# A change to a kernel

A Trainium2 kernel in Tile. Each change is traced through the code before it is run; then its result is given, and at the end why.

## The inputs

From the reference program:

~~~python
D_MODEL = 1024
BATCH = 1
SEQ = 1024
DEPTH = 2
GRID_W = 64
CTX_LEN = 256
N_EVEN = (DEPTH + 1) // 2
N_ODD = DEPTH // 2
EPS = 1e-6
RWKV_HEAD = 64
RWKV_HEADS = (3 * D_MODEL // 4) // RWKV_HEAD
RWKV_W = RWKV_HEADS * RWKV_HEAD
LORA_W = 64
LORA_A = 64
FOUR_GROUPS = 4
FOUR_W = D_MODEL - RWKV_W
FOUR_GROUP_W = FOUR_W // FOUR_GROUPS
MIX_W = RWKV_W + FOUR_W
N_SHIFT = 3 * RWKV_W + 2 * LORA_W + 2 * LORA_A
EVEN_IN = N_SHIFT + RWKV_W + 2 * FOUR_W
RWKV_GN_EPS = 64e-5
RET_HEADS = 8
RET_HEAD = D_MODEL // RET_HEADS
RET_W = RET_HEADS * RET_HEAD
ODD_IN = 4 * RET_W
RET_CHUNK = 128
ROPE_BASE = 10000.0
kernel_name = "hybrid_rwkv7_fnet_retention_dit"
_drawn_inputs = setup_inputs
def setup_inputs(seed: int = 0) -> dict:
    key = jax.random.key(seed)
    ks = jax.random.split(key, 24)
    f32 = jnp.float32
    nrm = lambda k, shape, s: jax.random.normal(k, shape, f32) * s
    D = D_MODEL
    gam = 1.0 - 2.0 ** (-5.0 - jnp.arange(RET_HEADS, dtype=f32))
    return {
        'x': nrm(ks[0], (BATCH, SEQ, D), 1.0),
        'c': nrm(ks[1], (BATCH, D), 1.0),
        'ctx': nrm(ks[2], (BATCH, CTX_LEN, D), 1.0),
        'c_ctx': nrm(ks[3], (D,), 1.0),
        'ada_w': nrm(ks[4], (DEPTH, D, 3 * D), D ** -0.5),
        'ada_b': nrm(ks[5], (DEPTH, 3 * D), 0.02),
        'norm_pre': 1.0 + nrm(ks[6], (DEPTH, D), 0.05),
        'norm_post': 1.0 + nrm(ks[7], (DEPTH, D), 0.05),
        'ev_w_in': nrm(ks[8], (N_EVEN, D, EVEN_IN), D ** -0.5),
        'ev_mu': jax.random.uniform(ks[9], (N_EVEN, N_SHIFT), f32),
        'ev_w0': jax.random.uniform(ks[10], (N_EVEN, 2, RWKV_W), f32, -4.0, 0.5),
        'ev_w2': nrm(ks[11], (N_EVEN, 2, LORA_W, RWKV_W), 0.1 * LORA_W ** -0.5),
        'ev_a0': nrm(ks[12], (N_EVEN, 2, RWKV_W), 0.5),
        'ev_a2': nrm(ks[13], (N_EVEN, 2, LORA_A, RWKV_W), 0.1 * LORA_A ** -0.5),
        'ev_k_k': 0.85 + nrm(ks[14], (N_EVEN, RWKV_W), 0.05),
        'ev_k_a': 1.0 + nrm(ks[15], (N_EVEN, RWKV_W), 0.05),
        'ev_r_k': nrm(ks[16], (N_EVEN, RWKV_HEADS, RWKV_HEAD), 0.1),
        'ev_lnx_g': 1.0 + nrm(ks[17], (N_EVEN, RWKV_W), 0.05),
        'ev_lnx_b': nrm(ks[18], (N_EVEN, RWKV_W), 0.02),
        'ev_w_out': nrm(ks[19], (N_EVEN, MIX_W, D), MIX_W ** -0.5),
        'od_w_in': nrm(ks[20], (N_ODD, D, ODD_IN), D ** -0.5),
        'od_decay_logit': (jnp.log(gam) - jnp.log1p(-gam)) + nrm(ks[21], (N_ODD, 2, RET_HEADS), 0.1),
        'od_w_out': nrm(ks[22], (N_ODD, RET_W, D), RET_W ** -0.5),
    }
def setup_inputs(seed=0):
    import zlib
    import numpy as np
    out = dict(_drawn_inputs(seed))
    spreads = {}
    factors = {'ev_w2': 4.58, 'ev_lnx_b': 4.288}
    for name, (base, spread) in spreads.items():
        noise = np.random.default_rng([zlib.crc32(name.encode()), seed]).standard_normal(out[name].shape)
        drawn = base * np.exp(spread * noise) if base else spread * noise
        out[name] = __import__('jax').numpy.asarray(drawn.astype(out[name].dtype))
    for name, factor in factors.items():
        out[name] = (out[name] * factor).astype(out[name].dtype)
    return out
~~~

## The kernel

This version passes the check below. Parts that the changes do not touch are left out, as marked.

~~~python
import math
from contextlib import ExitStack
import numpy as np
import concourse.bacc as bacc
import concourse.bass as bass
import concourse.tile as tile
from concourse import mybir
from concourse.bass_utils import run_bass_kernel_spmd
F32 = mybir.dt.float32
F32R = mybir.dt.float32r
AF = mybir.ActivationFunctionType
ALU = mybir.AluOpType
AX = mybir.AxisListType
PSUM = bass.MemoryType.PSUM
DRAM = bass.MemoryType.DRAM
CDEC = math.exp(-0.5)
T = 1280
BL = [(0, 256), (256, 512), (768, 512)]
EW = 3
NQ = 0
# ... lines 21 to 37 stand in the diff
KF2 = 5
RPL = {2:"l1",3:"b4 t",4:"l1",5:"T l1",6:"S l2",7:"l1 k4"}
AP = ()
KP = ()
VPL = {0:"B",2:"l2",3:"l2",4:"l2 q o0",5:"u",6:"o1 p"}
LPL = {0:"o0",1:"u",2:"o1 p",6:"b4"}
# ... lines 44 to 58 stand in the diff
TT = 1
TS = 7
RW = (2,1,1,1)
def host_consts():
    f = np.float32
    c = {}
    t = np.arange(128)
    c["ident"] = np.eye(128)
    same = (t[:, None] // 64) == (t[None, :] // 64)
    s = np.arange(64)
    a = s[:, None] < s[None, :]
    r = s[:, None] <= s[None, :]
# ... lines 71 to 79 left out
    c["mscan"] = np.broadcast_to((np.arange(384) % 64 != 0)[None], (128, 384))
# ... lines 81 to 104 left out
    inv = f(10000.0) ** (-np.arange(0, 64, 2, dtype=f) / f(64))
    ang = (rc[:, :, None] * inv.astype(f)).reshape(1024, 64).T.astype(np.float64)
# ... lines 107 to 110 left out
    c["xpos"] = np.broadcast_to(np.stack([t + 1, 128 - t], 0)[None], (128, 2, 128))
    c["zpos"] = np.concatenate([np.broadcast_to(127 - t[:, None], (128, 8)), np.broadcast_to(t[:, None], (128, 8))], 1)
# ... lines 113 to 148 left out
def pieces(d, p0, n):
# ... lines 150 to 153 left out
    if p0 < 256:
        m = min(n, 256 - p0)
        out.append((0, m, 256 - p0 - m))
    if m < n:
        out.append((m, n - m, 1536 - p0 - n))
# ... lines 159 to 168 left out
def load_consts(g, names, pool):
    nc = g.nc
    for n in names:
        ap = g.I[n]
        t = pool.tile(list(ap.shape), F32, name=n)
        nc.sync.dma_start(t, ap)
        g.K[n] = t
def setup(g, es):
    nc, tc = g.nc, g.tc
    cp = es.enter_context(tc.tile_pool(name="cp", bufs=1, reuse_waits="tile"))
    g.cp = cp
    es.enter_context(tc.manual_schedule())
# ... lines 181 to 193 left out
def derived(g):
# ... lines 195 to 197 left out
    def sl(n):
        nonlocal o
# ... lines 200 to 216 left out
    nc.vector.tensor_tensor(out=muc, in0=g.col("mu").unsqueeze(1).broadcast_to([128, 6, 20]),
                            in1=g.K["cls"].unsqueeze(2).broadcast_to([128, 6, 20]), op=ALU.mult)
# ... lines 219 to 233 left out
class LateAda:
    def __init__(self, g, pool):
        self.g, self.pool, self.todo, self.ld = g, pool, list(range(16)), []
        ada_sides(g, pool)
    def load(self, s, buf):
        n = self.todo.pop(0)
        self.g.nc.sync.dma_start(buf, self.g.I["ada_w"][1].rearrange("(k p) f -> p k f", p=128)[:, :, 128 * n : 128 * n + 128])
        self.ld.append((s, n, buf))
# ... lines 242 to 245 left out
        for f, (_, _, aw) in enumerate(ld):
# ... lines 247 to 260 left out
        for nm, src in (("adbb", g.I["ada_b"][l : l + 1, 2048 + f0 : 2048 + f0 + 256]), ("adnb", g.I["npost"][l : l + 1, f0 : f0 + 256])):
# ... lines 262 to 268 left out
    pa = pp.tile([128, 512], F32, tag="gen", name=f"pada{l}_{n}")
# ... lines 270 to 275 left out
def ada_columns(g, l, at, ap, pc):
# ... lines 277 to 282 left out
    dst = (g.shc, g.scc)[which][:, l, k0 : k0 + n, :]
# ... lines 284 to 287 left out
def ada_second(g, ld, ap, sp, pp):
    nc = g.nc
    mm = nc.tensor.matmul
    l, n = ld[:2]
    if n < 8:
        ada_columns(g, l, (n // 4, 2 * (n % 4)), ap, pp.tile([128, 512], F32, tag="gen", name=f"padc{l}_{n}"))
# ... lines 294 to 297 left out
            pg = pp.tile([128, 512], F32, tag="gen", name=f"padg{l}_{n}_{s}")
# ... lines 299 to 310 left out
        pt = pp.tile([128, 512], F32, tag="gen", name=f"ptr{name}_{k}")
# ... lines 312 to 316 left out
def split_T(g, pts, c0, l, s, hh, hl, sp):
    nc = g.nc
    for k in range(0, 8, 2):
# ... lines 320 to 325 left out
        eng = nc.gpsimd if k % 4 else nc.vector
        eng.tensor_tensor(out=ld, in0=hv, in1=hd.bitcast(F32), op=ALU.subtract)
class Ada:
    def __init__(self, g, es):
        self.g = g
        self.wp = es.enter_context(g.tc.tile_pool(name="awp", bufs=1, reuse_waits="tile"))
        self.sp = es.enter_context(g.tc.tile_pool(name="sp0", bufs=1, reuse_waits="tile"))
# ... lines 333 to 339 left out
        for _ in range(n):
# ... lines 341 to 345 left out
def front(g, A, load, split, steps):
    nc, tc = g.nc, g.tc
    hh, hl = g.hh, g.hl
    with ExitStack() as es:
        xp = es.enter_context(tc.tile_pool(name="xp", bufs=1, reuse_waits="tile"))
# ... lines 351 to 391 left out
        def modulate(i):
# ... lines 393 to 397 left out
            for k in (2 * i, 2 * i + 1):
                eng = nc.gpsimd if k % 2 == 0 else nc.vector
# ... lines 400 to 450 left out
        for i, (st, mv) in enumerate(((wh, g.hh), (wh, g.hl), (wl, g.hh))):
# ... lines 452 to 477 left out
def gate_tile(g, ps, ft):
    nc = g.nc
    pc, pl = ps
    dst = g.D["G"][6 + ft - 28] if ft >= 28 else g.D["G"][ft - 20]
# ... lines 482 to 494 left out
        for i, (st, mv) in enumerate(((wh, g.hh), (wh, g.hl), (wl, g.hh))):
# ... lines 496 to 519 left out
def fourier(g, i, fT):
    nc, fp, K = g.nc, g.fp, g.K
    mm, vt, gt_ = nc.tensor.matmul, nc.vector.tensor_tensor, nc.gpsimd
# ... lines 523 to 549 left out
        pt = g.gen.tile([128, 512], F32, tag="gen", name=f"pf{nm}")
        for j, (src, m) in enumerate(parts):
# ... lines 552 to 565 left out
    pt = g.gen.tile([128, 512], F32, tag="gen", name=f"pfc{i}")
# ... lines 567 to 571 left out
        pt = g.gen.tile([128, 512], F32, tag="gen", name=f"pfl{i}_{par}")
# ... lines 573 to 579 left out
class Pair:
# ... lines 581 to 610 left out
    def norm(self):
        g, p, nc = self.g, self.p, self.g.nc
        pn = g.gen.tile([128, 512], F32, tag="gen", name=f"pn{p}")
        for j in range(10):
            nc.tensor.matmul(pn[:, 2 * j : 2 * j + 2], lhsT=self.sq[:, 128 * j : 128 * j + 128], rhs=g.K["selh"], start=True, stop=True)
        self.rn = g.sm.tile([128, 20], F32, tag="rn", name=f"rn{p}")
        nc.vector.tensor_scalar(out=self.rn, in0=pn[:, :20], scalar1=1e-24, scalar2=None, op0=ALU.max)
        nc.gpsimd.tensor_tensor(out=self.rn, in0=self.rn, in1=g.K["mhalf"].broadcast_to([128, 20]), op=ALU.pow)
    def values(self):
# ... lines 620 to 622 left out
            pv = g.gen.tile([128, 512], F32, tag="gen", name=f"pvt{p}_{t0}")
# ... lines 624 to 627 left out
        for e in range(2):
            src = vt[64 * e : 64 * e + 64]
            dst = g.D["VT"][p // 2].rearrange("t (s e) x f -> e t s x f", e=2)
# ... lines 631 to 641 left out
        for src, w, wh, dst, bias in ((g.WL[d], g.LW["w2"], self.wh[0], sgd, g.w0h), (g.AL[d], g.LW["a2"], self.wh[1], thd, g.a0h)):
            for b0, bn in BL:
                pa = g.gen.tile([128, 512], F32, tag="gen", name=f"pa{p}_{d}_{b0}")
# ... lines 645 to 652 left out
        pb = g.gen.tile([128, 512], F32, tag="gen", name=f"pb{p}")
# ... lines 654 to 657 left out
    def spread(self):
        g, p, nc = self.g, self.p, self.g.nc
        self.kk = g.pt.tile([128, T], F32, tag="kk", name=f"kk{p}")
        src = g.D["RN"][p].rearrange("(j h) t -> h j t", h=2)
# ... lines 662 to 665 left out
        for b0, bn in BL:
# ... lines 667 to 678 left out
    def operands(self, d, hf):
# ... lines 680 to 708 left out
        nc.sync.dma_start(g.D["AR"][p // 2][:, 10 * hf : 10 * hf + 10, 2 * d + p % 2], ar)
        nc.sync.dma_start(g.D["BK"][p // 2][:, 10 * hf : 10 * hf + 10, 2 * d + p % 2], bk)
# ... lines 711 to 717 left out
    def bonus(self):
        g, p, nc, v = self.g, self.p, self.g.nc, self.v
        for b0, bn in BL:
            pb = g.gen.tile([128, 512], F32, tag="gen", name=f"pbo{p}_{b0}")
            u = self.kd[0][:, b0 : b0 + bn]
            nc.tensor.matmul(pb[:, :bn], lhsT=g.K["onesbd"], rhs=u, start=True, stop=True)
            nc.vector.tensor_tensor(out=u, in0=pb[:, :bn], in1=v[:, b0 : b0 + bn], op=ALU.mult)
            yield
        (nc.gpsimd if p == g.npair - 1 else nc.sync).dma_start(g.D["Y0"][p], self.kd[0])
def phaseA(g, B=None):
    nc, tc = g.nc, g.tc
    es, el, ep = ExitStack(), ExitStack(), ExitStack()
    hp = es.enter_context(tc.tile_pool(name="hp", side="right", bufs=1, reuse_waits="tile"))
    g.hh = hp.tile([128, 8, T], F32R, name="hh")
    g.hl = hp.tile([128, 8, T], F32R, name="hl")
    g.wp = es.enter_context(tc.tile_pool(name="wp", side="right", bufs=3, reuse_waits="tile"))
# ... lines 734 to 743 left out
    def split(j):
        if j < len(halves):
            i, h = halves[j]
            wts.setdefault(i, {})[h] = w_split(g, seq[i], h, raw.pop((i, h)))
    g.gen = ep.enter_context(tc.tile_pool(name="gna", bufs=2, space=PSUM, reuse_waits="tile"))
    g.pg = ep.enter_context(tc.tile_pool(name="pg", bufs=2, space=PSUM, reuse_waits="tile"))
    at = [2]
# ... lines 751 to 756 left out
    def gemm(plan={}):
        i = at[0]
        at[0] += 1
        out, steps = product(i)
        for k in range(8):
            if k % 4 == 0:
                ahead(2 * i + 2 + k // 4)
            next(steps)
            for f in plan.get(k, ()):
                f()
        return out
    def some(gen, n):
        def f():
            for _ in range(n):
                next(gen, 0)
# ... lines 772 to 816 left out
    g.sm = e1.enter_context(tc.tile_pool(name="smA", bufs=2, reuse_waits="tile"))
# ... lines 818 to 824 left out
    next(F0)
    F1 = fourier(g, 1, fourier_in(g, f1, 1))
    next(F1)
# ... lines 828 to 833 left out
    for p in range(g.npair + 1):
# ... lines 835 to 841 left out
        if not old:
            P.wsplit()
            P.square()
            P.norm()
            pr = gemm({0: [lambda: P.take(2, v)], 1: [some(lo0, 2)], 2: [some(lo0, 2)], 3: [some(lo0, 2)], KT: [P.turned, some(lo1, 2)], KF: [P.spread, some(lo1, 2)], 6: [some(lo1, 2)], 7: [some(keys, 4)]})
        elif P:
# ... lines 848 to 850 left out
            P.norm()
# ... lines 852 to 868 left out
    next(B, 0)
    g.mp = e1.enter_context(tc.tile_pool(name="mpG", bufs=GB, reuse_waits="tile"))
    g.pg = e1.enter_context(tc.tile_pool(name="pgG", bufs=4, space=PSUM, reuse_waits="tile"))
    for i in range(at[0], len(seq)):
        ahead(2 * i + 2)
        for k in gate_blocks(g, seq[i], wts[i]):
            if k == 3:
                ahead(2 * i + 3)
            next(B, 0)
    e1.close()
    es.close()
def phaseB(g):
    nc, tc = g.nc, g.tc
    mm = nc.tensor.matmul
    es, et = ExitStack(), ExitStack()
    K = g.K
    tail = Ctx()
    g.tail = tail
# ... lines 887 to 894 stand in the diff
    NG = g.npair // 2
# ... lines 896 to 907 stand in the diff
            ARR.append(pool.tile([128, 4, 128], F32, name=f"arr{i}"))
        for i in range(n0, n1):
            SCR.append(pool.tile([128, 4, 2, 128], F32, name=f"scr{i}"))
        for i in z:
            ZS.append(pool.tile([128, 4, 4, 64], F32, name=f"zs{i}"))
            nc.gpsimd.memset(ZS[i], 0.0)
    def inverse_of(s):
        return ZS[s // 4 % 3][:, s % 4]
    tail.consts = lambda: load_consts(g, ["cenbd"], tail.tp)
    for i in range(NB):
# ... lines 918 to 924 stand in the diff
        return tail.gen.tile([128, 512], F32, tag="gen", name=name)
    def load_ops(s):
        if 0 <= s < NS:
            AR[s] = ARR[s % (L + 3)]
            nc.sync.dma_start(AR[s], g.D["AR"][s // 20][:, s % 20])
            BK[s] = BKP[s % NB]
            nc.sync.dma_start(BK[s], g.D["BK"][s // 20][:, s % 20])
    def load_v(k):
        if k < NS // 2:
            VU[k] = st.rp.tile([128, 2, 4, 2, 64], F32, tag="vu", name=f"vu{k}", bufs=2)
            if k % 10 == 0:
                nc.gpsimd.memset(VU[k][0:64, 0], 0.0)
            (nc.scalar if VQ else nc.sync).dma_start(VU[k][64:128].rearrange("p c x h v -> p c x (h v)"), g.D["VT"][k // 10][:, 2 * k % 20 : 2 * k % 20 + 2])
    def load_y(gi, b0):
        Y[gi, b0] = st.pd.tile([128, 2, 256], F32, tag="y", name=f"y{gi}_{b0}", bufs=NY)
        for q in range(2):
            nc.sync.dma_start(Y[gi, b0][:, q], g.D["Y0"][2 * gi + q][:, b0 : b0 + 256])
    def load_group(gi):
        if 0 <= gi < NG:
            PCS[gi] = st.sm.tile([128, 2, 2, 20], F32, tag="pc", name=f"pc{gi}")
            for q in range(2):
                nc.sync.dma_start(PCS[gi][:, :, q], g.D["PC"][2 * gi + q])
            if gi:
                load_y(gi, 0)
    def steps(m):
        return min(8, NS - 8 * m)
    def scores(s):
        for x in range(4):
            for h in range(2):
                for m in range(2):
                    mm(PSC[H[m], h, 128 * x : 128 * x + 128], lhsT=BK[s][H[h], x, H[m]], rhs=AR[s][H[h], x, :], start=True, stop=True, tile_position=(64 * h, 64 * m))
    def masked(s):
        sc = SC[s] = SCR[s % (L + 1)]
        for d in range(2):
# ... lines 959 to 967 stand in the diff
            nc.scalar.dma_start(BR[s], g.D["BK"][s // 20][:, s % 20])
    def arow(s):
        if 0 <= s < NS:
            for h in range(2):
                nc.scalar.copy(SC[s][0:64, :, h, 0:64], AR[s][H[h], :, 0:64])
    def tok(s):
        if 0 <= s < NS:
            BT[s] = st.rp.tile([128, 4, 128], F32, tag="bt", name=f"bt{s}", bufs=NT)
            pt = gtile(f"pt{s}")
            br = BR.pop(s)
# ... lines 978 to 995 stand in the diff
            n, k = 31 - s, s + 1
            tv = tp[:, : k * n].rearrange("p (a b) -> p a b", b=n)
            eng.tensor_tensor(out=tv, in0=ZZ[:, 0:k, s : s + 1].broadcast_to([U, k, n]), in1=TL[:, s : s + 1, s + 1 : 32].broadcast_to([U, k, n]), op=ALU.mult)
            zo = ZZ[:, 0:k, s + 1 : 32]
# ... lines 1000 to 1027 stand in the diff
    def offd1_out(s):
        if not 0 <= s < NS:
# ... lines 1030 to 1050 stand in the diff
        for q in range(2):
            nc.sync.dma_start(cg[:, 2 + q], g.D["G"][2 * gi + q][:, bs])
        pc = gtile("pcen" + nm)
# ... lines 1054 to 1126 stand in the diff
        diag(s)
# ... lines 1128 to 1134 stand in the diff
        rows(ER[st.tick % len(ER)])
        yield
    rp = st.rp = es.enter_context(tc.tile_pool(name="rp", side="right", bufs=1, reuse_waits="tile"))
    slots(rp, E, L + 1, E + EA, L + 3, range(EZ, 3))
    st.pd = es.enter_context(tc.tile_pool(name="pd", bufs=2, reuse_waits="tile"))
    cq = es.enter_context(tc.tile_pool(name="cq", bufs=1, reuse_waits="tile"))
    sm = st.sm = es.enter_context(tc.tile_pool(name="sm", bufs=2, reuse_waits="tile"))
    late_ada = LateAda(g, cq)
    for i in range(2):
        Y2P.append(cq.tile([128, 2, 4, 64], F32, name=f"y2p{i}"))
        nc.gpsimd.memset(Y2P[i], 0.0)
    tail.gen = tail.eg.enter_context(tc.tile_pool(name="gen", bufs=2, space=PSUM, reuse_waits="tile"))
# ... lines 1147 to 1154 stand in the diff
        for j in AL.get(s, ()):
            late_ada.load(s, SCR[j % (L + 1)].rearrange("p x h t -> p (x h) t"))
    def late_sum(s):
# ... lines 1158 to 1169 stand in the diff
                continue
            if i != 4:
                buf = SCR[[j for j in range(NS - L - 1, NS) if j % (L + 1) >= E][min(i, 4)] % (L + 1)].rearrange("p x h t -> p (x h) t")
            else:
                buf = ZS[(NS // 4 - 2) % 3].rearrange("p c x t -> p (c x t)").rearrange("p (k t) -> p k t", t=128)
            if i in (2, 3):
                tail.pre[0][i - 2] = buf
                nc.sync.dma_start(buf, g.D["YT"][:, :, 128 * (i - 2) : 128 * (i - 1)].rearrange("k p t -> p k t"))
            else:
                k = len(tail.pre[1])
                tail.pre[1][k] = buf.rearrange("p k t -> p (k t)")
                nc.sync.dma_start(tail.pre[1][k], g.I["w_eo"][128 * k : 128 * k + 128, :])
    def fetch(s):
        nonlocal nl
        while nl <= ns + NB - 1 and nl < max(s, 0) + L + 3:
            load_ops(nl)
            nl += 1
    def scored():
        nonlocal ns
        masked(ns)
# ... lines 1190 to 1196 stand in the diff
            scores(ns)
# ... lines 1198 to 1204 stand in the diff
        rows(RW[i % 4])
    rows_until(0)
    offd1(0)
    offd1_out(0)
    tok(0)
    offd2(0)
    offd2_out(0)
    arow(0)
    load_late(1)
    for s in range(NS):
        gi, c = divmod(s, 20)
        st.s = s
        if c == 16:
            load_group(gi + 1)
        for b0 in {2: (256, 1024), 6: (512, 768)}.get(c, ()):
            load_y(gi, b0)
        ar, sc, vu, z = AR[s], SC[s], VU[s // 2][:, s % 2], inverse_of(s)
        pc = PCS[gi].rearrange("p d q c -> p (d q) c")[:, :, c : c + 1]
        rows_until(s + 1)
# ... lines 1224 to 1230 stand in the diff
        offd1_out(s + 1)
        if c % 2 == 0:
            PY = pw.tile([128, 4, 2, 64], F32, tag="py", name=f"pyo{s}", bufs=2)
        for x in range(4 if c else 0):
            for h in range(2):
                mm(PY[H[h], x, c % 2], lhsT=STS[s % 2][H[h], x], rhs=ar[H[h], x, 64:128], start=x == 0, stop=False, tile_position=(64 * h, 64 * h))
        for x in range(4):
# ... lines 1238 to 1257 stand in the diff
                tt(out=VU[(s + 1) // 2][0:64, (s + 1) % 2, :, h], in0=inc[H[h]], in1=pc[H[h]].broadcast_to([64, 4, 64]), op=ALU.mult)
            tt(out=STS[1 - s % 2], in0=inc, in1=pc.broadcast_to([128, 4, 64]), op=ALU.mult)
        if ahead:
            scored()
        fetch(s)
        slot(2)
        for x in range(4):
            for h in range(2):
                mm(PY[H[h], x, c % 2], lhsT=vu[:, x, h], rhs=sc[:, x, h, 64:128], start=c == 0 and x == 0, stop=x == 3, tile_position=(0, 64 * h))
        if c % 2 == 1:
            for d in range(2):
                (off, n, lo), = pieces(d, 64 * (c - 1), 128)
                b0 = lo // 256 * 256
                yv = Y[gi, b0][:, :, lo - b0 : lo - b0 + 128]
                if d == 1:
# ... lines 1273 to 1298 stand in the diff
    yield
class OutProj:
    def __init__(self, g, name, src, order, wp, yp, up, pp, nyr=1, pre=None):
        self.yr, self.st = pre or ({}, {})
        self.nw, self.nyr = len(self.st), nyr
        self.g, self.name, self.src, self.order = g, name, src, order
        self.yp, self.up, self.pp = yp, up, pp
        self.W = [[wp.tile([128, 1024], F32R, name=f"{name}{k}_{i}") for i in range(2)] for k in range(8)]
        self.y, self.ps = {}, {}
    def wfetch(self):
        k = self.nw
        self.nw += 1
        if k < 8:
            self.st[k] = self.up.tile([128, 1024], F32, tag="u", name=f"{self.name}s{k}")
            for e in range(2):
                fs = slice(512 * e, 512 * e + 512)
                self.g.nc.sync.dma_start(self.st[k][:, fs], self.g.I[self.name][128 * k : 128 * k + 128, fs])
    def weights(self, k):
        nc, st = self.g.nc, self.st.pop(k)
        wh, wl = self.W[k]
        for e in range(2):
            fs = slice(512 * e, 512 * e + 512)
            nc.scalar.copy(wh[:, fs], st[:, fs])
            nc.vector.tensor_tensor(out=wl[:, fs], in0=st[:, fs], in1=wh[:, fs].bitcast(F32), op=ALU.subtract)
        self.wfetch()
    def fetch(self, i, ks=slice(0, 8), eng=None):
        if i < len(self.order) and not (i in self.yr and ks.start == 0):
# ... lines 1326 to 1328 left out
            (eng or self.g.nc.sync).dma_start(self.yr[i][:, ks], self.src[ks, :, 128 * t : 128 * t + 128].rearrange("k p t -> p k t"))
    def split(self, i, ks=slice(0, 8)):
# ... lines 1331 to 1335 left out
        nc.scalar.copy(yh[:, ks], yr[:, ks])
# ... lines 1337 to 1341 left out
    def products(self, t, ks, bs=(0, 1)):
        if ks[0] == 0:
            self.ps[t] = self.pp.tile([128, 1024], F32, tag="wide", name=f"po{self.name}{t}_{bs[0]}")
        ps, (yh, yl) = self.ps[t], self.y[t]
        for k in ks:
            W = self.W[k]
            for i, (st, mv) in enumerate(((yh, W[0]), (yh, W[1]), (yl, W[0]))):
                for b in bs:
                    self.g.nc.tensor.matmul(ps[:, 512 * b : 512 * b + 512], lhsT=st[:, k, :], rhs=mv[:, 512 * b : 512 * b + 512], start=(k == 0 and i == 0), stop=(k == 7 and i == 2))
    def rows(self, t):
        nc, nm = self.g.nc, f"{self.name}{t}"
        u = self.up.tile([128, 1024], F32, tag="u", name="u" + nm)
# ... lines 1354 to 1356 left out
        return self.ps.pop(t), ss, u
# ... lines 1358 to 1360 left out
    def start(self):
        self.fetch(0)
        while self.nw < 3:
            self.wfetch()
        yield
        self.weights(0)
        self.load(0)
        yield
        self.weights(1)
        self.load(1)
        yield
        for t, k in self.plan():
# ... lines 1373 to 1375 left out
            yield
def phaseC(g, tail, hh, hl, wide, gen, pre, enter):
# ... lines 1378 to 1381 left out
    up = ey.enter_context(tc.tile_pool(name="upC", bufs=3, reuse_waits="tile"))
    order = [0, 1, 4, 5, 6, 7, 2, 3, 8, 9]
    O = OutProj(g, "w_eo", g.D["YT"], order, wp, yp, up, wide, pre=tail.pre)
# ... lines 1385 to 1388 left out
    def xload(i):
        if i < 10:
            t = order[i]
            xs[t] = tail.tp.tile([128, 1024], F32, tag="x1", name=f"x1_{t}")
# ... lines 1393 to 1399 left out
    def rest(i):
        t = order[i]
        x, u = xs.pop(t), us[t]
# ... lines 1403 to 1412 left out
    def evac(i):
        split_T(g, pts.pop(i), 128 * order[i], 1, 1 if order[i] < 2 else 0, hh, hl, tail.tp)
    pts = {}
    for i, _ in enumerate(O.start()):
        if i == TT or i >= TS:
            tail.step()
# ... lines 1419 to 1444 left out
    yield
# ... lines 1446 to 1448 left out
    tail.close()
def decay_setup(g, pool):
# ... lines 1451 to 1453 left out
    nc.sync.dma_start(x, g.I["dlog"].broadcast_to([128, 16]))
# ... lines 1455 to 1485 left out
    def tile(self, shape, dtype, tag, name):
        self.n += 1
        return self.p[self.n % 4].tile(shape, dtype, tag=tag, name=name)
def no_tail(g):
    tail, et = Ctx(), ExitStack()
    tail.tp = et.enter_context(g.tc.tile_pool(name="tp", bufs=2, reuse_waits="tile"))
    tail.eg = ExitStack()
    tail.gen = tail.eg.enter_context(g.tc.tile_pool(name="gen", bufs=3, space=PSUM, reuse_waits="tile"))
    tail.step, tail.close = lambda: None, et.close
    return tail
def phaseCD(g, tail):
    nc, tc = g.nc, g.tc
    mm = nc.tensor.matmul
    tt, stt = nc.vector.tensor_tensor, nc.vector.scalar_tensor_tensor
    with ExitStack() as es:
# ... lines 1501 to 1505 left out
        gm = es.enter_context(tc.tile_pool(name="gmD", side="right", bufs=2, space=PSUM, reuse_waits="tile"))
        gen = Gens(tail.gen, es.enter_context(tc.tile_pool(name="gxD", side="right", bufs=2, space=PSUM, reuse_waits="tile")))
        rp = er.enter_context(tc.tile_pool(name="wrD", side="right", bufs=2, reuse_waits="tile"))
# ... lines 1509 to 1517 left out
        def gtile(name):
            return gen.tile([128, 512], F32, tag="gen", name=name)
# ... lines 1520 to 1546 left out
        def split(i):
# ... lines 1548 to 1557 left out
            eng = nc.gpsimd if i > 1 else nc.vector
            eng.tensor_tensor(out=wl, in0=raw.pop(i), in1=wh.bitcast(F32), op=ALU.subtract)
        at = [0]
# ... lines 1561 to 1641 left out
        def states(o):
# ... lines 1643 to 1647 left out
            for i0 in (0, 4, 8):
                for d in range(2):
# ... lines 1650 to 1654 left out
                    for i in range(i0, min(i0 + 4, 9)):
                        r = L.hp.tile([128, 128], F32, tag=f"R{d}_{i}", name=f"R{h}_{d}_{i}")
                        src = ps[:, 128 * (i - i0) : 128 * (i - i0) + 128]
# ... lines 1658 to 1671 left out
                ss = L.hp.tile([128, 4], F32, tag="rv", name=f"rv{h}_{c0}", bufs=2)
# ... lines 1673 to 1684 left out
        def stats(o):
            for j, c0 in enumerate((0, 4)):
                rv = o.ss[j]
                nc.vector.tensor_scalar(out=rv, in0=rv, scalar1=4.0 / 128, scalar2=4.0 * 128 * 1e-6, op0=ALU.mult, op1=ALU.add)
                nc.gpsimd.tensor_tensor(out=rv, in0=rv, in1=K["mhalf"].broadcast_to([128, 4]), op=ALU.pow)
                yv = o.y2[:, 128 * c0 : 128 * c0 + 512].rearrange("p (c e) -> p c e", e=128)
                tt(out=yv, in0=yv, in1=rv.unsqueeze(2).broadcast_to([128, 4, 128]), op=ALU.mult)
        def normed(o):
            h = o.h
            for c0 in (0, 4):
                pb = gtile(f"pnb{h}_{c0}")
# ... lines 1696 to 1700 left out
        C = phaseC(g, tail, hh, hl, gm, gen, lambda: (load(0), load(1)), enter)
        next(C)
        old = None
        for h in range(8):
            o = Head()
            o.h = h
            if h % 2 == 0:
# ... lines 1708 to 1710 left out
                for t in (0, 2, 4, 6, 8) if h else (0, 4, 6, 2, 8):
                    if h == 0 and t == 6:
                        next(C, 0)
                        cp = es.enter_context(tc.tile_pool(name="cpD", bufs=1, reuse_waits="tile"))
# ... lines 1715 to 1718 left out
                        L.hp = es.enter_context(tc.tile_pool(name="hpD", bufs=1, reuse_waits="tile"))
                        L.vp.append(L.hp)
# ... lines 1721 to 1723 left out
                    if old and t < 6:
                        next(st, 0)
# ... lines 1726 to 1753 left out
            else:
                last_gates(o)
                er.close()
                E = phaseE(g, es, gm)
                next(E)
# ... lines 1759 to 1762 left out
        if EO:
            next(E)
        outputs(old)
        if not EO:
            next(E)
        next(E)
        stats(old)
        next(E)
        normed(old)
        next(E, 0)
def phaseE(g, es, wide):
    nc, tc = g.nc, g.tc
    wp = es.enter_context(tc.tile_pool(name="wpE", side="right", bufs=1, reuse_waits="tile"))
    yp = es.enter_context(tc.tile_pool(name="ypE", side="right", bufs=2, reuse_waits="tile"))
    up = es.enter_context(tc.tile_pool(name="upE", side="right", bufs=3, reuse_waits="tile"))
    O = OutProj(g, "w_oo", g.D["Y2"], list(range(8)), wp, yp, up, wide, 2)
# ... lines 1779 to 1784 left out
    def finish(t):
        ps, ss, u = O.rows(t)
        x = xs.pop(t)
# ... lines 1788 to 1791 left out
    def last(t):
        nm = f"{t}_l"
        x, vec = xs.pop(t), nc.vector
        u = up.tile([128, 1024], F32, tag="u", name="u" + nm)
        ss = [yp.tile([128, 1], F32, tag=f"sl{b}", name=f"sl{b}", bufs=1) for b in range(2)]
        hs = [slice(0, 512), slice(512, 1024)]
        v = up.tile([128, 1024], F32, tag="u", name="v" + nm)
# ... lines 1799 to 1811 left out
    lo, hi = slice(0, 6), slice(6, 8)
# ... lines 1813 to 1816 left out
    yield
# ... lines 1818 to 1821 left out
    yield
    plan = O.plan()
    for i, (t, k) in enumerate(plan[:E6]):
        if i == E5:
            yield
# ... lines 1827 to 1829 left out
    yield
# ... lines 1831 to 1852 left out
DSH = {
# ... lines 1854 to 1860 left out
    "AR": [3, 128, 20, 4, 128],
    "BK": [3, 128, 20, 4, 128],
    "X1": [8, 128, 1024],
    "Y2": [8, 128, 1024],
}
def body(g, es):
    setup(g, es)
    g.a_done = False
    B = phaseB(g)
    phaseA(g, B)
    g.a_done = True
    next(B)
    phaseCD(g, g.tail)
# ... lines 1874 to 1880 stand in the diff
    g.out = nc.dram_tensor("out_0_dram", [1024, 1024], F32, kind="ExternalOutput").ap()
    with tile.TileContext(nc) as tc, ExitStack() as es:
        g.tc = tc
        dp = es.enter_context(tc.tile_pool(name="scr", bufs=1, space=DRAM))
        for n, s in DSH.items():
            g.D[n] = dp.tile(s, F32, name="scr_" + n)
        body(g, es)
    nc.finalize()
    r = run_bass_kernel_spmd(nc, [arrays], core_ids=[0])
    return np.asarray(r.results[0]["out_0_dram"]).reshape(1, 1024, 1024)
~~~

## The check

Each version is built for the chip and then run in the instruction-level simulator with its race detector on. The run must end, and the outputs must be finite and agree with the reference within bounds. A version can fail by a data race, a semaphore race, a deadlock, NaN or inf, wrong values, a read of memory that it has not written, or a refusal by the build. The simulator fills memory that was never written with NaN and refuses most reads of bytes that still belong to an earlier tile. Tile gives a tile its slot at its first write; tiles of one tag take their slots in the order in which the code first writes them, while other ready work may be reordered; a deadlock over slots is found when the kernel is built. The race detector takes semaphore waits and drains, with what follows from them, as order. Queue order serves between TensorE's matmuls and transposes, except in the row-tile case below; on another engine it does not order a compute instruction's write after an earlier compute instruction's read, whatever the distance. It also counts as data races, when nothing orders them, two engines on one PSUM bank and 32-partition quadrant, reads included; two matmuls from different row tiles of one tiling mode into one bank and quadrant; and two Pool instructions in which different Q7 cores both read or both write the same 16 partitions, the cores being counted from each operand's start partition. A wait on an engine's compute instruction covers its earlier compute instructions. Most reads of SBUF or PSUM bytes last written under another tensor's name are refused, padding included.

## Change 1, to the kernel above

~~~diff
--- before.py
+++ after.py
@@ -21,17 +21,10 @@
 NB = 3
 NT = 2
 YS = 0
-BQ = 3
 EO = 1
 E5 = 0
 E6 = 3
-N1 = 0
-N2 = 1
-N3 = 0
-N4 = 1
-N5 = 0
 VQ = 0
-TQ = 1
 KT = 4
 KF = 5
 KT2 = 3
@@ -44,15 +37,15 @@
 AG = 1
 AL = {43:(42,),44:(43,),45:(44,),46:(42,),47:(43,),48:(45,),49:(42,),50:(43,),51:(45,),52:(42,),53:(43,),54:(45,),55:(42,),56:(43,),57:(42,),58:(43,)}
 NR = 2
-CU = (0, 5, 9)
-PR = 7
+CU = (2, 5)
+PR = 8
 EZ = 1
 ER = (2,2,2)
-SW = (4,4)
+SW = 1
 GB = 4
 EA = 3
 LL = 18
-WT = (3,6,3)
+WT = 3
 PS = (50,51,57,58,57,58)
 RM = {1:(3,3,3,3)}
 NY = 6
@@ -887,8 +880,11 @@
     tail.tp = et.enter_context(tc.tile_pool(name="tp", bufs=2, reuse_waits="tile"))
     tail.eg = ExitStack()
     tail.close = et.close
+    def advance(j):
+        j[1] = next(j[0], None)
+        return j[1] is not None
     def step():
-        tail.jobs = [j for j in tail.jobs if next(j, 0) is None]
+        tail.jobs = [j for j in tail.jobs if advance(j)]
     tail.step = step
     ident = K["ident"]
     tt, stt = nc.vector.tensor_tensor, nc.vector.scalar_tensor_tensor
@@ -896,12 +892,12 @@
     NS = 20 * NG
     L = LL
     E = 8
+    PES, ACTS = "tensor", "scalar"
     H = [slice(0, 64), slice(64, 128)]
     cp = es.enter_context(tc.tile_pool(name="cpB", bufs=1, reuse_waits="tile"))
     load_consts(g, ["mask2"], cp)
     ps2 = es.enter_context(tc.tile_pool(name="psc", side="right", bufs=1, space=PSUM, reuse_waits="tile"))
     PSC = ps2.tile([128, 2, 512], F32, name="psc")
-    dr = es.enter_context(tc.tile_pool(name="drl", bufs=2, space=DRAM))
     ZS, Y2P, BKP, SCR, ARR = [], [], [], [], []
     def slots(pool, n0, n1, a0, a1, z):
         for i in range(a0, a1):
@@ -918,7 +914,10 @@
         BKP.append(cp.tile([128, 4, 128], F32, name=f"bkp{i}"))
     slots(cp, 0, E, 0, E + EA, range(EZ))
     ip = cp
-    BR, AR, BK, VU, SC, BT, Y, PCS, DN = {}, {}, {}, {}, {}, {}, {}, {}, {}
+    TLS = [ip.tile([128, 32, 32], F32, name=f"tl{i}") for i in range(2)]
+    ZZT = ip.tile([128, 32, 32], F32, name="zz")
+    TPT = ip.tile([128, 256], F32, name="tp")
+    BR, AR, BK, VU, SC, BT, Y, PCS = {}, {}, {}, {}, {}, {}, {}, {}
     st = Ctx()
     st.out = nc.sync
     def gtile(name):
@@ -959,9 +958,10 @@
             src = PSC[:, :, 256 * d : 256 * d + 256].rearrange("p h (q t) -> p q h t", q=2)
             tt(out=sc[:, 2 * d : 2 * d + 2], in0=src, in1=K["mask2"][:, d].unsqueeze(1).unsqueeze(1).broadcast_to([128, 2, 2, 128]), op=ALU.mult)
     def diag(s):
-        if s % 8 == 0:
-            DN[s // 8] = dr.tile([steps(s // 8), 8, 64, 64], F32, tag="dn", name=f"dn{s // 8}")
-        nc.sync.dma_start(DN[s // 8][s % 8].rearrange("u s t -> s u t"), SC[s][0:64, :, :, 0:64].rearrange("s x h t -> s (x h) t"))
+        m, c = divmod(s, 8)
+        for b in range(2):
+            bs, u0 = slice(32 * b, 32 * b + 32), 8 * steps(m) * b + 8 * c
+            nc.sync.dma_start(TLS[m % 2][u0 : u0 + 8], SC[s][bs, :, :, bs].rearrange("s x h t -> (x h) s t"))
     def load_late(s):
         if 0 <= s < NS:
             BR[s] = st.rp.tile([128, 4, 128], F32, tag="br", name=f"br{s}", bufs=NR)
@@ -978,18 +978,9 @@
             for x in range(4):
                 nc.tensor.transpose(pt[:, 128 * x : 128 * x + 128], br[:, x, :], ident)
             nc.scalar.copy(BT[s].rearrange("p x f -> p (x f)"), pt)
-    def fetch_tl(m):
-        TL = ip.tile([16 * steps(m), 32, 32], F32, tag="tl", name=f"tl{m}")
-        n = 8 * steps(m)
-        src = DN[m].rearrange("c u s t -> (c u) s t")
-        for b in range(2):
-            bs = slice(32 * b, 32 * b + 32)
-            (nc.sync if TQ else nc.gpsimd).dma_start(TL[n * b : n * b + n], src[:, bs, bs])
-        return TL
-    def inv(m, TL):
+    def inv(m):
         U, eng = 16 * steps(m), nc.gpsimd
-        ZZ = ip.tile([U, 32, 32], F32, tag="z", name=f"z{m}")
-        tp = ip.tile([U, 256], F32, tag="tp", name=f"tp{m}")
+        TL, ZZ, tp = TLS[m % 2][:U], ZZT[:U], TPT[:U]
         eng.memset(ZZ, 0.0)
         eng.memset(ZZ.rearrange("p s t -> p (s t)")[:, ::33], 1.0)
         for s in range(31):
@@ -1000,28 +991,26 @@
             eng.tensor_tensor(out=zo, in0=zo, in1=tv, op=ALU.add)
             if s < 30:
                 yield
-        DZ = dr.tile([U, 32, 32], F32, tag="dz", name=f"dz{m}")
-        eng.dma_start(DZ, ZZ)
-        DX = dr.tile([U // 2, 32, 32], F32, tag="dx", name=f"dx{m}")
         eng.tensor_copy(out=TL[: U // 2].rearrange("p t s -> p s t"), in_=ZZ[: U // 2])
-        eng.dma_start(DX, TL[: U // 2])
         for i in range(steps(m) // 4):
-            back.append((2 * m + i, st.tick + st.wait[1], DZ, DX))
+            back.append((2 * m + i, st.tick + st.wait))
         yield
-    def bring(q, t, DZ, DX):
-        n, i = 8 * steps(q // 2), q % 2
+    def bring(q, t):
+        m, i = divmod(q, 2)
+        n = 8 * steps(m)
         for c in range(4):
-            nc.sync.dma_start(SC[4 * q + c][0:32, :, :, 0:32].rearrange("t x h s -> t (x h) s"), DX[32 * i + 8 * c : 32 * i + 8 * c + 8].rearrange("u t s -> t u s"))
+            u0 = 32 * i + 8 * c
+            nc.sync.dma_start(SC[4 * q + c][0:32, :, :, 0:32].rearrange("t x h s -> (x h) t s"), TLS[m % 2][u0 : u0 + 8])
         for b in range(2):
             for h in range(2):
-                src = DZ[n * b + 32 * i : n * b + 32 * i + 32].rearrange("(i h) s t -> h s i t", h=2)[h]
-                dst = ZS[q % 3][64 * h + 32 * b : 64 * h + 32 * b + 32, :, :, 32 * b : 32 * b + 32].rearrange("p c x t -> p (c x) t")
-                nc.sync.dma_start(dst, src)
+                u0 = n * b + 32 * i + h
+                dst = ZS[q % 3][64 * h + 32 * b : 64 * h + 32 * b + 32, :, :, 32 * b : 32 * b + 32].rearrange("p c x t -> (c x) p t")
+                nc.sync.dma_start(dst, ZZT[u0 : u0 + 31 : 2])
     def offd1(s):
         if not 0 <= s < NS:
             return
         sc = SC[s]
-        py = UP[:, 256:384]
+        py = IN[:, 256:384]
         for x in range(4):
             for h in range(2):
                 mm(py[H[h], 32 * x : 32 * x + 32], lhsT=sc[0:64, x, h, 0:64], rhs=sc[0:64, x, h, 0:32], start=True, stop=True, tile_position=(0, 64 * h))
@@ -1030,21 +1019,22 @@
             return
         for h in range(2):
             r0 = 64 * h + 32
-            nc.scalar.copy(Y2P[s % 2][r0 : r0 + 32, h, :, 0:32], UP[r0 : r0 + 32, 256:384].rearrange("p (x t) -> p x t", t=32))
+            nc.scalar.copy(Y2P[s % 2][r0 : r0 + 32, h, :, 0:32], IN[r0 : r0 + 32, 256:384].rearrange("p (x t) -> p x t", t=32))
     def offd2(s):
         if not 0 <= s < NS:
             return
         Z = inverse_of(s)
+        st.py = gtile(f"py{s}")
         for x in range(4):
             for h in range(2):
-                mm(UP[H[h], 384 + 32 * x : 416 + 32 * x], lhsT=Y2P[s % 2][:, h, x, :], rhs=Z[:, x, 32:64], start=True, stop=True, tile_position=(0, 64 * h))
+                mm(st.py[H[h], 32 * x : 32 * x + 32], lhsT=Y2P[s % 2][:, h, x, :], rhs=Z[:, x, 32:64], start=True, stop=True, tile_position=(0, 64 * h))
     def offd2_out(s):
         if not 0 <= s < NS:
             return
         Z = inverse_of(s)
         for h in range(2):
-            nc.scalar.copy(Z[64 * h : 64 * h + 32, :, 32:64], UP[64 * h : 64 * h + 32, 384:512].rearrange("p (x t) -> p x t", t=32))
-    def norm(gi, b0):
+            nc.scalar.copy(Z[64 * h : 64 * h + 32, :, 32:64], st.py[64 * h : 64 * h + 32, 0:128].rearrange("p (x t) -> p x t", t=32))
+    def norm(gi, b0, live):
         y, nm = Y.pop((gi, b0)), f"{gi}_{b0}"
         bs = slice(b0, b0 + 256)
         cg = tail.tp.tile([128, 4, 256], F32, tag="x1", name="cg" + nm)
@@ -1054,73 +1044,58 @@
         for i in range(4):
             ys = slice(128 * (i % 2), 128 * (i % 2) + 128)
             mm(pc[:, 128 * i : 128 * i + 128], lhsT=y[:, i // 2, ys], rhs=K["cenbd"], start=True, stop=True)
-        if gi == NG - 1 and c == 19:
-            yield
+        yield ACTS
         sq = tail.tp.tile([128, 512], F32, tag="hv", name="sq" + nm)
         x = cg[:, 0:2].rearrange("p q t -> p (q t)")
         nc.scalar.copy(x, pc)
         nc.scalar.activation(sq, pc, AF.Square)
         rv = tail.tp.tile([128, 8], F32, tag="rv", name="rv" + nm)
-        yield
         nc.vector.reduce_sum(rv, sq.rearrange("p (a v) -> p a v", v=64), axis=AX.X)
         nc.vector.tensor_scalar(out=rv, in0=rv, scalar1=1.0 / 64, scalar2=64e-5, op0=ALU.mult, op1=ALU.add)
         nc.gpsimd.tensor_tensor(out=rv, in0=rv, in1=K["mhalf"].broadcast_to([128, 8]), op=ALU.pow)
-        if N1:
-            yield
         xv = x.rearrange("p (a v) -> p a v", v=64)
-        (nc.gpsimd if N2 else nc.vector).tensor_tensor(out=xv, in0=xv, in1=rv.unsqueeze(2).broadcast_to([128, 8, 64]), op=ALU.mult)
-        yield
+        nc.gpsimd.tensor_tensor(out=xv, in0=xv, in1=rv.unsqueeze(2).broadcast_to([128, 8, 64]), op=ALU.mult)
+        yield PES
+        if live:
+            yield ACTS
+            yield PES
         pb = gtile("pgn" + nm)
         for i in range(4):
             nc.tensor.transpose(pb[:, 128 * i : 128 * i + 128], x[:, 128 * i : 128 * i + 128], ident)
-        if N3:
-            yield
+        yield ACTS
         for q in range(2):
             p = 2 * gi + q
             nc.scalar.activation(cg[:, q], pb[:, 256 * q : 256 * q + 256], AF.Identity, bias=g.lbh[:, p : p + 1], scale=g.lgh[:, p : p + 1])
-        if N4:
-            yield
-        (nc.gpsimd if N5 else nc.vector).tensor_tensor(out=cg[:, 0:2], in0=cg[:, 0:2], in1=cg[:, 2:4], op=ALU.mult)
+        nc.vector.tensor_tensor(out=cg[:, 0:2], in0=cg[:, 0:2], in1=cg[:, 2:4], op=ALU.mult)
         for q in range(2):
             st.out.dma_start(g.D["YT"][2 * gi + q][:, bs], cg[:, q])
-        yield
-    ivs, nms, new, back, ajobs = [], [], [], [], []
-    st.tick, st.wait, st.s = 0, (1, 1), -1
-    def begin():
-        m = new.pop(0)[0]
-        ivs.append([m, inv(m, fetch_tl(m)), st.tick + st.wait[0]])
+    ivs, nms, back, ajobs = [], [], [], []
+    st.tick, st.wait, st.s = 0, SW, -1
     def row():
         if next(ivs[0][1], 0) == 0:
             ivs.pop(0)
     def rows(n):
         st.tick += 1
-        if back and st.tick >= back[0][1] and (st.s >= 4 * back[0][0] - BQ or not back[0][0] % 2) and len(ZS) == 3:
+        if back and st.tick >= back[0][1] and (back[0][0] == 0 or len(ZS) == 3 and st.s >= 4 * back[0][0] - 8):
             bring(*back.pop(0))
-        if new and st.tick >= new[0][1] and not ivs:
-            begin()
         for _ in range(n):
             if ivs and st.tick >= ivs[0][2]:
                 row()
     def slot(j):
         rows(RM.get(ivs[0][0] if ivs else -1, RW)[j])
     def rows_until(s):
-        while new and new[0][0] <= s // 8:
-            begin()
         while ivs and ivs[0][0] <= s // 8:
             row()
         while back and back[0][0] <= s // 4:
             bring(*back.pop(0))
-    def norms(n):
-        for _ in range(n):
-            if nms:
-                if next(nms[0], 0) == 0:
-                    nms.pop(0)
-                    norms(1)
+    def stage(s, kind):
+        for j in list(nms if s >= NS - 5 else nms[:1]):
+            if j[1] == kind and not advance(j):
+                nms.remove(j)
     for s in range(NB):
         load_ops(s)
     for _ in range(EW):
         yield
-    st.wait = SW
     for s in range(E):
         scores(s)
         masked(s)
@@ -1128,7 +1103,7 @@
         if s + NB < E + EA:
             load_ops(s + NB)
         if s == 7:
-            new.append((0, st.tick + 2))
+            ivs.append((0, inv(0), st.tick + 2))
         rows(0)
         yield
     while not g.a_done:
@@ -1147,8 +1122,9 @@
     pw = es.enter_context(tc.tile_pool(name="pw", side="right", bufs=1, space=PSUM, reuse_waits="tile"))
     STS = [cq.tile([128, 4, 64], F32, name=f"state{i}") for i in range(2)]
     WT1 = cq.tile([128, 4, 64], F32, name="wt")
-    WS = pw.tile([128, 512], F32, name="ws")
-    UP = pw.tile([128, 512], F32, name="up")
+    WU = pw.tile([128, 512], F32, name="wu")
+    WS, UP = WU[:, 0:256], WU[:, 256:512]
+    IN = pw.tile([128, 512], F32, name="inc")
     nl, ns = E + EA, E
     tail.pre = ({}, {})
     def late_load(s):
@@ -1158,12 +1134,6 @@
         m = len([x for x in late_ada.ld if x[0] <= s - AG or s == NS - 1])
         if m:
             ajobs.extend(late_ada.first(gtile, min(m, 2)))
-    def stage(s):
-        nonlocal nms
-        if s < NS - 5:
-            norms(1)
-        else:
-            nms = [j for j in nms if next(j, 0) is None]
     def pre(s):
         for i, v in enumerate(PS):
             if s != v:
@@ -1190,7 +1160,8 @@
         diag(ns)
         ns += 1
         if ns % 8 == 0 or ns == NS:
-            new.append(((ns - 1) // 8, st.tick + WT[0]))
+            m = (ns - 1) // 8
+            ivs.append((m, inv(m), st.tick + WT))
     def more(s):
         if ns <= min(s + L, NS - 1):
             fetch(s)
@@ -1198,7 +1169,6 @@
             scored()
     load_v(0)
     load_late(0)
-    st.wait = WT[1:]
     load_group(0)
     for i in range(PR):
         more(-1)
@@ -1224,7 +1194,7 @@
         for x in range(4):
             for h in range(2):
                 mm(WS[H[h], 64 * x : 64 * x + 64], lhsT=sc[:, x, h, 0:64], rhs=vu[:, x, h], start=True, stop=True, tile_position=(0, 64 * h))
-        nc.scalar.copy(WT1.rearrange("p x v -> p (x v)"), WS[:, 0:256])
+        nc.scalar.copy(WT1.rearrange("p x v -> p (x v)"), WS)
         slot(0)
         pre(s)
         offd1(s + 1)
@@ -1238,20 +1208,21 @@
             for h in range(2):
                 mm(UP[H[h], 64 * x : 64 * x + 64], lhsT=z[H[h], x], rhs=WT1[H[h], x], start=True, stop=True, tile_position=(64 * h, 64 * h))
         for h in range(2):
-            nc.scalar.copy(vu[0:64, :, h], UP[H[h], 0:256].rearrange("p (x v) -> p x v", v=64))
+            nc.scalar.copy(vu[0:64, :, h], UP[H[h]].rearrange("p (x v) -> p x v", v=64))
         ahead = ns <= min(s + L, NS - 1)
         if ahead:
             scores(ns)
         slot(1)
         arow(s + 1)
+        stage(s, ACTS)
         if s % 2 == 0:
             load_v(s // 2 + 1)
         if c < 19:
             for x in range(4):
-                pst = WS[:, 256 + 64 * x : 320 + 64 * x]
+                pst = IN[:, 64 * x : 64 * x + 64]
                 for h in range(2):
                     mm(pst[H[h]], lhsT=BT[s][:, x, H[h]], rhs=vu[:, x, h], start=True, stop=True, tile_position=(0, 64 * h))
-            inc = WS[:, 256:512].rearrange("p (x v) -> p x v", v=64)
+            inc = IN[:, 0:256].rearrange("p (x v) -> p x v", v=64)
             if c:
                 tt(out=inc, in0=inc, in1=STS[s % 2], op=ALU.add)
             for h in range(2):
@@ -1273,26 +1244,28 @@
                     yv = yv[:, :, ::-1]
                 tt(out=yv, in0=PY[:, 2 * d : 2 * d + 2].rearrange("p q c t -> p q (c t)"), in1=yv, op=ALU.add)
         offd2(s + 1)
+        offd2_out(s + 1)
         tok(s + 1)
-        offd2_out(s + 1)
         if s == YS:
             load_y(0, 0)
         if s == 2:
             tail.consts()
         load_late(s + 2)
         late_load(s)
-        stage(s)
+        for b0 in {3: (0,), 15: (512, 768), 19: (256, 1024)}.get(c, ()):
+            nms.append([norm(gi, b0, s < NS - 5), PES])
+        stage(s, PES)
         late_sum(s)
         while ajobs:
             late_ada.second(ajobs.pop(0))
         if s in CU:
             more(s)
-        for b0 in {3: (0,), 15: (512, 768), 19: (256, 1024)}.get(c, ()):
-            nms.append(norm(gi, b0))
         slot(3)
     st.out = nc.gpsimd
     while len(nms) > 2:
-        nms = [j for j in nms[:-2] if next(j, 0) is None] + nms[-2:]
+        for j in list(nms[:-2]):
+            if not advance(j):
+                nms.remove(j)
     tail.jobs = nms
     tail.step()
     es.close()
@@ -1874,7 +1847,7 @@
 def kernel(**inputs):
     arrays = host_arrays({k: np.asarray(v) for k, v in inputs.items()})
     arrays.update(host_consts())
-    nc = bacc.Bacc("TRN2", target_bir_lowering=False, num_devices=1)
+    nc = bacc.Bacc("TRN2", target_bir_lowering=False, num_devices=1, dynamic_dma_scratch_size=8192)
     g = Ctx()
     g.nc, g.K, g.D, g.npair = nc, {}, {}, 6
     g.I = {k: nc.dram_tensor(k, v.shape, mybir.dt.from_np(v.dtype), kind="ExternalInput").ap() for k, v in arrays.items()}
~~~

### Trace

1. The diff, hunk by hunk.
 - Constants: BQ, N1..N5 and TQ go; CU=(2,5), PR=8, SW=1, WT=3.
 - `advance`/`step`: a job becomes a pair [generator, kind].
 - PES/ACTS are added; the DRAM pool `drl` goes.
 - `TLS` (2 × [128,32,32]), `ZZT` and `TPT` become fixed tiles of `cp`, replacing tags tl, z, tp.
 - `diag`: DMA from SC straight into TLS. `fetch_tl` goes; `inv` works on the fixed tiles; DZ and DX go.
 - `bring`: DMAs from TLS and ZZT straight into SC and ZS.
 - `offd1`: output to `IN[:,256:384]`. `offd2`: output to a `gen` tile `st.py`.
 - `norm`: yields a kind, and now yields between matmul and evacuation.
 - `rows`, `rows_until`, `stage`: new scheduling; `new`/`begin` go.
 - PSUM: WS and UP become halves of `WU`; `IN` is a second bank.
 - Main loop: `stage(s, ACTS)` after slot(1); norms are appended before `stage(s, PES)`, which precedes `late_sum`.
 - End: `nms` drain rewritten. Bacc gets `dynamic_dma_scratch_size=8192`.

2. PSUM space. Before: PSC 2 banks, ws, up, py×2, gen×2 = 8. After: PSC 2, wu, inc, py×2, gen×2 = 8. It fits. Accumulation: WS, UP, the `IN` increments and `offd1` are all single matmuls with `start=True, stop=True`, so a cleared bit in the bank costs no partial sum. WS and UP share a bank, and the ACT copy of WS precedes the UP matmuls through WT1. `offd1` and the increments both use row tile 0. Closed.

3. SBUF space. TLS adds one 4 KiB tile over the former single tl slot; z and tp are unchanged. The scratch falls by 8 KiB if the default is the 16 KiB that the Trainium skill gives for the SBUF page's descriptor carveout. Growth is small; no sum is needed.

4. New DMA operands. `SC[s][bs, :, :, bs].rearrange("s x h t -> (x h) s t")` puts an SBUF partition dimension second, and `bring` does the same on its destinations. Can that stand? The Trainium skill's DMA page says an SBUF-side pattern whose non-leading dim steps partitions mis-addresses on the chip, and that neuron-cc rejects only the plain transposed form. The printed lines do not settle whether this build or the simulator applies either, so this stays an open risk of a refusal or wrong data. Shapes agree: source (8,32,32), destination 8 partitions of 32×32.

5. Reuse of `ZZT`, steady state. `inv(m)` takes 31 advances with work plus one to end (30 yields for s=0..29, then the final yield). RW gives 5 rows per s. ns reaches 24 at s=5 through `more`, then one chunk per s with ns=s+18. `inv(3)` is appended at s=13, after slot(1); WT=3 starts it at slot(0) of s=14. Rows 31 and 32 fall in slot(0) of s=20. `bring(6)` is at slot(1) and `bring(7)` at slot(2) of s=20 (condition 4·7-8=20 holds). `inv(4)` starts at s=22. Closed for full blocks.

6. Last block. `inv(6)` is appended at s=37 (chunk 55) and starts at slot(0) of s=38; 30 rows run through s=43; rows 31 and 32 are in slot(0) of s=44, and the second pops it. `inv(7)` was appended at s=41 (chunk 59), so its start tick is long past. Slot(1) of s=44: `bring(12)`, one bring per call, then one row of `inv(7)`, whose `eng.memset(ZZ, 0.0)` covers `ZZT[:64]`. Slot(2): `bring(13)` reads `ZZT[u0 : u0 + 31 : 2]` with u0=64b+32+h; for b=0 these are partitions 32..63, already overwritten. Chunks 52..55 would get a wrong top-left inverse block. Ordered and finite: wrong values, if the run gets that far.

7. TLS reuse. The first write for block m+2 is chunk 8m+16, scored at s=8m-2 in steady state, after the brings of block m. For m=0: chunk 16 at s=0 after slot(1), and `bring(1)` at slot(0) of s=0 at the latest. Closed.

8. `gen` slots. `tail.gen` is opened with `name="gen", bufs=2`. Users now: `tok`, `st.py`, norm's `pc` and `pb`, late_ada's tiles. `offd2`/`offd2_out` and `tok` each evacuate their tile in the same call group, so each takes a slot briefly. Norm's `pc` is now held: matmuls in a PES stage, then `yield ACTS`, then `nc.scalar.copy(x, pc)` and the Square in the next s's ACTS stage. For s<55, `nms[:1]` advances only one norm, so one slot is held and the other serves the rest. Closed there.

9. From s=55. NS=60, so `s >= NS - 5` selects all of `nms`. At s=55, c=15 and (512,768) append two norms just before `stage(s, PES)`. Older norms: four from s=35 and s=39 at three s each run to about s=47, and the one from s=43 to about s=50, so `nms` holds exactly these two. Both advance in this stage: `pcen2_512` and `pcen2_768` take both slots, and both are read only in `stage(56, ACTS)`.

10. Does anything need a third tile before that? `late_sum(55)` follows at once. AL loads one tile at s=54, and AG=1 counts loads with x[0] <= 54, so m=1 and `late_ada.first(gtile, min(m, 2))` runs. The body of `first` is left out, but it is handed `gtile`, whose only pool and tag are `gen`; the ada helpers shown also allocate tag "gen". Its TensorE write must wait for `pcen2_512` to be released.

11. Is that a cycle? The releasing ACT copy stands in `stage(56, ACTS)`. In ACT's in-order stream it follows `nc.scalar.copy(WT1..., WS)` of s=56. That copy needs the WS matmuls of s=56, which follow the blocked late-ada matmul in PE's stream (`manual_schedule`; MATMULs run in program order). PE waits on ACT and ACT waits on PE. Could the removed code have hidden this? It read `pc` with no yield except at `gi == NG - 1 and c == 19`, and stage stood before the append, so at s=56 each `pc` was evacuated within its own step. The cycle is new. It recurs at s=56: `live` is False, so two `pb` are transposed and held past `late_sum(56)`.

12. Remaining places. The `nms` drain after s=59 and the job pairs agree in form: `advance` returns False on exhaustion, and `yield PES`/`ACTS` are strings, not None. Closed.

13. Weighing. The slot cycle at s=55 follows from two slots, two held tiles and one more allocation, and a deadlock over slots is found at build, before any value is computed. The ZZT overwrite at s=44 would show only in a run. The transposed SBUF DMAs are a rival refusal at build, unsettled by the printed lines. Forecast: the build finds a deadlock over `gen` slots.

Verdict before the run: it deadlocks (chance of passing: 8 in 100).

### Result

The version deadlocked.

~~~text
DeadlockException: Deadlock detected!
Tile padb11_12109 (needed by I-12110, InstMatmult from kernel.py::242) is waiting for a slot of tag 'gen' of pool 'gen' (bufs=2); all of that tag's slots are held by pcen2_512_12096, pcen2_768_12104.
If the tiles on a line above must be live at the same time, raise bufs= for their tag or give some of them another tag.
  line 1855, in kernel: with tile.TileContext(nc) as tc, ExitStack() as es:
~~~

## Trying a fix

Steps 9 to 11 found it: `pcen2_512` and `pcen2_768` hold both `gen` slots when `padb11` asks in `late_sum(55)`. The late-ada work must precede `stage(s, PES)`. Step 6's overwrite of `ZZT` is mended too: no inversion row may run while `back` holds blocks.

~~~diff
--- before.py
+++ after.py
@@ -1080,5 +1080,5 @@
             bring(*back.pop(0))
         for _ in range(n):
-            if ivs and st.tick >= ivs[0][2]:
+            if ivs and not back and st.tick >= ivs[0][2]:
                 row()
     def slot(j):
@@ -1253,10 +1253,10 @@
         load_late(s + 2)
         late_load(s)
+        late_sum(s)
+        while ajobs:
+            late_ada.second(ajobs.pop(0))
         for b0 in {3: (0,), 15: (512, 768), 19: (256, 1024)}.get(c, ()):
             nms.append([norm(gi, b0, s < NS - 5), PES])
         stage(s, PES)
-        late_sum(s)
-        while ajobs:
-            late_ada.second(ajobs.pop(0))
         if s in CU:
             more(s)
~~~

After `stage(s, ACTS)` no norm holds a `gen` tile, so `late_sum(s)` finds both slots, at s=55, 56 and 59 alike. With the gate, `inv(7)` starts in slot(3) of s=44, after `bring(13)`, and ends about s=50, before s=56. Remaining risks: the last two `pb` tiles stay held from the tail step at i=1 to i=7, over left-out lines; the transposed SBUF DMAs and the 8192-byte scratch are untested. Passing looks more likely than not. Chance of passing: 72 in 100.

The patched version was refused by the build.

~~~text
ValueError: I-4698: neuron-cc cannot compile the DMA traced at kernel.py:964. Its source access pattern on scr0_4618 is [[128, 8], [1024, 32], [1, 32]] ([step, count] in elements, after Bass reshaped it to match the other side), starting at element 0. Dim 0 has a step of 128, but dim 0 on SB visits partitions, which are 1024 elements apart in this tensor. To stay inside one partition, make that partition dim 0 with a count of 1 and put the steps in later dims, for example tile[p : p + 1, :].rearrange("o (a b) -> o a b", b=...). To visit several partitions, step a multiple of 1024 elements, or issue one DMA for each step of dim 0.
  line 1861, in kernel: nc.finalize()
~~~

### A second try, on top of the first

The slot deadlock is gone; the build now refuses what it hid, the risk of step 4. Line 964 is the DMA of `diag`. Its source on `scr0` has dim 0 stepping 128 elements 8 times, the (x h) blocks, while partitions lie 1024 apart and stand second. The change set this off by copying SC straight into TLS: source partitions are s, destination partitions are u, and one DMA cannot lead with both. `bring` has the same slip twice, in its destinations on SC and ZS. A repair needs partitions first on each SBUF side. Either single-partition copies or an intermediate in DRAM would do. The latter keeps few DMAs and uses access patterns the passing kernel had, so only these copies regain a hop; the fixed tiles, scheduling and PSUM layout stay.

~~~diff
--- before.py
+++ after.py
@@ -899,4 +899,5 @@
     ps2 = es.enter_context(tc.tile_pool(name="psc", side="right", bufs=1, space=PSUM, reuse_waits="tile"))
     PSC = ps2.tile([128, 2, 512], F32, name="psc")
+    dr = es.enter_context(tc.tile_pool(name="drl", bufs=2, space=DRAM))
     ZS, Y2P, BKP, SCR, ARR = [], [], [], [], []
     def slots(pool, n0, n1, a0, a1, z):
@@ -960,7 +961,9 @@
     def diag(s):
         m, c = divmod(s, 8)
+        dn = dr.tile([8, 64, 64], F32, tag="dn", name=f"dn{s}")
+        nc.sync.dma_start(dn.rearrange("u s t -> s u t"), SC[s][0:64, :, :, 0:64].rearrange("s x h t -> s (x h) t"))
         for b in range(2):
             bs, u0 = slice(32 * b, 32 * b + 32), 8 * steps(m) * b + 8 * c
-            nc.sync.dma_start(TLS[m % 2][u0 : u0 + 8], SC[s][bs, :, :, bs].rearrange("s x h t -> (x h) s t"))
+            nc.sync.dma_start(TLS[m % 2][u0 : u0 + 8], dn[:, bs, bs])
     def load_late(s):
         if 0 <= s < NS:
@@ -999,12 +1002,16 @@
         m, i = divmod(q, 2)
         n = 8 * steps(m)
+        DX = dr.tile([32, 32, 32], F32, tag="dx", name=f"dx{q}")
+        nc.sync.dma_start(DX, TLS[m % 2][32 * i : 32 * i + 32])
+        DZ = dr.tile([64, 32, 32], F32, tag="dz", name=f"dz{q}")
+        for b in range(2):
+            nc.sync.dma_start(DZ[32 * b : 32 * b + 32], ZZT[n * b + 32 * i : n * b + 32 * i + 32])
         for c in range(4):
-            u0 = 32 * i + 8 * c
-            nc.sync.dma_start(SC[4 * q + c][0:32, :, :, 0:32].rearrange("t x h s -> (x h) t s"), TLS[m % 2][u0 : u0 + 8])
+            nc.sync.dma_start(SC[4 * q + c][0:32, :, :, 0:32].rearrange("t x h s -> t (x h) s"), DX[8 * c : 8 * c + 8].rearrange("u t s -> t u s"))
         for b in range(2):
             for h in range(2):
-                u0 = n * b + 32 * i + h
-                dst = ZS[q % 3][64 * h + 32 * b : 64 * h + 32 * b + 32, :, :, 32 * b : 32 * b + 32].rearrange("p c x t -> (c x) p t")
-                nc.sync.dma_start(dst, ZZT[u0 : u0 + 31 : 2])
+                src = DZ[32 * b : 32 * b + 32].rearrange("(i h) s t -> h s i t", h=2)[h]
+                dst = ZS[q % 3][64 * h + 32 * b : 64 * h + 32 * b + 32, :, :, 32 * b : 32 * b + 32].rearrange("p c x t -> p (c x) t")
+                nc.sync.dma_start(dst, src)
     def offd1(s):
         if not 0 <= s < NS:
~~~

Every SBUF side of these DMAs now leads with its partitions, and the DRAM sides do the permuting. `dn`, `dx` and `dz` take no SBUF, and each is written in full before it is read. No cycle arises there. The gate on `back` keeps `ZZT` intact until both brings have stored it. What remains is the left-out code of the tail and the halved DMA scratch; neither shows a fault in the printed lines. Chance of passing: 80 in 100.

The patched version passed the check.

The run confirms that the three repairs pass together; the patched version was not run on a chip. The reordering cures the slot cycle and leaves each norm's `yield ACTS` in place. The gate on `back`, tested by no run alone, can hold back the next inversion's first rows. It stands in `rows` alone; `rows_until` still runs rows without it, so the first try's "no inversion row may run while `back` holds blocks" holds for `rows` only. The DRAM hops give up the direct SBUF copies, a part of the change. The printed code shows no further place to mend.

## Why change 1 failed

Two rules decide. Tag `gen` has `bufs=2`, and while both slots are held a further tile gets one only when an earlier tile of the tag is released; this comes from the first message and the check. Before the change, `stage` stood ahead of both `late_sum` and the append, and `pc` was read in the step that wrote it, except for the norms appended at the last s, so `late_sum` found both slots free.

The second rule comes from the build's refusal: dim 0 of an SBUF access pattern in a DMA visits partitions. A copy that turns several partitions into a free dimension and a free dimension into several partitions cannot lead with partitions on both sides. `DN`, `DX` and `DZ` protected the old lines, because a DRAM side has no partitions to lead with.

On a chip. The build stops while the instructions are being ordered, so no program exists and nothing reaches a chip.

The trace in hindsight. Steps 9 to 11 decided the deadlock. Step 10 rested on the left-out body of `first`; the message settles that it takes tag `gen`. Step 4's doubt is settled by the second run: the build refuses the DMA of `diag`. The same form in `bring` was mended before any run reached it. Step 6's overwrite recounts, with `inv(7)` clearing `ZZT[:64]` in slot(1) of s=44 before `bring(13)` reads it in slot(2). No run showed it: the first version stopped in the build, and the gate was in both tries.

To carry over. When a generator's yield is moved between a PSUM tile's matmul and its evacuation, count the tiles of that tag held across the yield at the busiest step, together with the most tiles of the tag that the code before the resuming call needs at one time, against `bufs`. Tiles that are evacuated one after another there can share a slot. When a DRAM hop is removed, check that both SBUF sides of the direct DMA can still lead with their partitions.
